# A change to a kernel

A Trainium2 kernel in raw Bass. Each change is traced through the code before it is run; then its result is given, and at the end why.

## The inputs

From the reference program:

~~~python
D_MODEL = 1024
BATCH = 1
SEQ = 128
DEPTH = 2
DEC_BATCH = 1
DEC_SEQ = 128
PAST_LEN = 128
GRID_W = 64
N_EVEN = (DEPTH + 1) // 2
N_ODD = DEPTH // 2
HEAD_DIM = 64
NAT_HEADS = 8
NAT_WIN_H = 8
NAT_WIN_W = 16
DIFF_HEADS = 4
NAT_WIDTH = NAT_HEADS * HEAD_DIM
DIFF_WIDTH = DIFF_HEADS * 2 * HEAD_DIM
EVEN_IN = 3 * NAT_WIDTH + 3 * DIFF_WIDTH
EVEN_OUT = NAT_WIDTH + DIFF_WIDTH
ROPE_THETA = 10000.0
Q_BLOCK = 128
DN_HEADS = 8
DN_DK = 128
DN_DV = 128
DN_QK_WIDTH = DN_HEADS * DN_DK
DN_WIDTH = DN_HEADS * DN_DV
DN_CONV_CH = 2 * DN_QK_WIDTH + DN_WIDTH
DN_CONV = 3
DN_CHUNK = 64
ODD_IN = DN_CONV_CH + 4 * DN_HEADS + DN_WIDTH
N_EXPERTS = 16
N_GROUPS = 4
EXPERTS_PER_GROUP = N_EXPERTS // N_GROUPS
TOP_K = 2
EXPERT_FF = 512
ALPHA = (2 * DEPTH) ** 0.25
BETA = (8 * DEPTH) ** -0.25
EPS = 1e-5
kernel_name = 'nat_diffattn_deltanet_moe_diffusion_step'
F32 = jnp.float32
~~~

The reference program's inputs, by name, type and shape:

~~~text
x_prompt: float32 [1, 128, 1024]
x_sample: float32 [1, 128, 1024]
cache_nat_k: float32 [1, 1, 128, 8, 64]
cache_nat_v: float32 [1, 1, 128, 8, 64]
cache_diff_k: float32 [1, 1, 128, 4, 2, 64]
cache_diff_v: float32 [1, 1, 128, 4, 128]
state_delta: float32 [1, 1, 2, 8, 128, 128]
c: float32 [1, 1024]
c_ctx: float32 [1024]
w_in_even: float32 [1, 1024, 3072]
w_out_even: float32 [1, 1024, 1024]
nat_bias: float32 [1, 8, 15, 31]
diff_lam: float32 [1, 4, 64]
diff_subln: float32 [1, 128]
w_in_odd: float32 [1, 1024, 4128]
conv_odd: float32 [1, 3, 3072]
a_log_odd: float32 [1, 2, 8]
dt_bias_odd: float32 [1, 2, 8]
onorm_odd: float32 [1, 128]
w_out_odd: float32 [1, 1024, 1024]
ada_w: float32 [2, 1024, 6144]
ada_b: float32 [2, 6144]
ln_g: float32 [2, 2, 1024]
ln_b: float32 [2, 2, 1024]
router_w: float32 [1024, 16]
router_b: float32 [16]
moe_wg: float32 [2, 16, 1024, 512]
moe_wu: float32 [2, 16, 1024, 512]
moe_wd: float32 [2, 16, 512, 1024]
~~~

## The kernel

This version passes the check below. Parts that the changes do not touch are left out, as marked.

~~~python
from contextlib import ExitStack
import math
import concourse.bass as bass
from concourse import mybir
P = 128
D = 1024
KC = D // P
T = 256
SLOT = 4096
RING = 6
DEPTH = 2
N_EXP = 16
FF = 512
FC = FF // P
HEADS = 8
# ... lines 16 to 22 stand in the diff
EPS = 1e-5
LEVELS = 7
BIG = 1e30
# ... lines 26 to 28 left out
AX = mybir.AxisListType.X
CONST_W = {}
_at = 0
for _n, _w in (("ident", 128), ("mean", 128), ("le", 128), ("gt", 128), ("ge", 128), ("lt", 128),
               ("level", LEVELS * 128), ("half", LEVELS * 128), ("iota", 128), ("tile4", 4), ("rank4", 4), ("rank16", 16)):
# ... lines 34 to 45 left out
def build_program(nc, slots, x_t, consts, even_consts, params, nat_kc, nat_vc, diff_kc, diff_vc, nat_bias, lam_in, state0,
                  y_out, nk_out, nv_out, dk_out, dv_out, st_out):
    ctx = ExitStack()
    with ctx:
# ... lines 50 to 52 left out
        res = sb("res", [P, KC, T])
        act_t = sb("act_t", [P, KC, T])
# ... lines 55 to 58 left out
        arena = sb("arena", [P, 17408])
        flags = ctx.enter_context(nc.sbuf_tensor("flags", [P, 2, N_EXP], mybir.dt.int32))
        ones = sb("ones", [P, 1])
        ada_prod = sb("ada_prod", [P, 512])
        bank = [ctx.enter_context(nc.psum_tensor(f"bank{i}", [P, 512], F32)) for i in range(8)]
        def c_(name):
            a, b = CONST_W[name]
            return cst[:, a:b]
# ... lines 67 to 72 left out
        ident = c_("ident")
        sems = {}
        def S(name):
            if name not in sems:
                sems[name] = ctx.enter_context(nc.semaphore(name))
            return sems[name]
        slot_full = [S(f"slot_full{k}") for k in range(RING)]
        slot_free = [S(f"slot_free{k}") for k in range(RING)]
        mod_v = mod[:, :].rearrange("p (l j c s) -> p l j c s", l=DEPTH, j=6, c=KC)
# ... lines 82 to 90 left out
        mod_g = take(48)
        mod_b = take(48)
        ln_scaled = take(128)
# ... lines 94 to 107 left out
        s_at[0] = phases_at
        sp_x, sp_a, sp_b, g_tok, beta, nbeta, egc, kdec = (take(32) for _ in range(8))
        negA = take(16)
# ... lines 111 to 117 stand in the diff
        def ar(n, reset=False):
            if reset:
                a_at[0] = 0
            a_at[0] += n
            assert a_at[0] <= 17408, a_at[0]
            return arena[:, a_at[0] - n:a_at[0]]
# ... lines 124 to 129 left out
        bias = ar(1024).rearrange("p (h n) -> p h n", h=8)
# ... lines 131 to 139 left out
        ys = arena[:, 0:4096].rearrange("p (t n) -> p t n", t=4)
        yt = ar(5120).rearrange("p (c n) -> p c n", c=KC)
        yt_flat = arena[:, 5120:10240]
# ... lines 143 to 150 left out
        y_tok = arena[:, 0:2048].rearrange("p (s n) -> p s n", s=2)
# ... lines 152 to 170 left out
        decay = [f.rearrange("p (u d h n) -> p u d h n", u=2, d=2, h=4) for f in (act_flat, dqkv[:, 0, 1024:3072])]
        def bcast(ap, n):
            return ap.unsqueeze(2).to_broadcast([ap.shape[0], ap.shape[1], n])
# ... lines 174 to 177 left out
            def link(self, ins):
                ins.then_inc(self.sem, 1)
                self.n += 1
                self.eng.wait_ge(self.sem, self.n)
# ... lines 182 to 185 left out
        def meet(eng, name):
            meet_n[name] = meet_n.get(name, 0) + 1
            eng.drain().then_inc(S("phase_done"), 1)
            eng.wait_ge(S("phase_done"), 4 * meet_n[name])
        def at_ring(n0, off=0):
            return (n0 + off) % RING, (n0 + off) // RING
        def wait_slot(eng, n0, off=0, turns=None):
            k, t = at_ring(n0, off)
            if turns is None:
                eng.wait_ge(slot_full[k], 16 * (t + 1))
            else:
                eng.wait_ge(slot_full[k], turns * 16 + 16 * (t + 1))
            return k
        def ada_wait(eng, job):
            eng.wait_ge(S("ada_by_dve"), job + 1)
            if job in POOL_JOBS:
                eng.wait_ge(S("ada_by_pool"), POOL_JOBS.index(job) + 1)
        def ada_part(eng, ch, streams, job, chunks=range(KC)):
            k, t = at_ring(ADA_SLOTS[job])
            w = ring[:, k, :].rearrange("p (c n) -> p c n", c=KC)
            if chunks[0] == 0:
                eng.wait_ge(slot_full[k], 16 * (t + 1))
# ... lines 208 to 225 left out
            if 1 in streams and chunks[-1] == KC - 1:
                ada_wait(eng, job)
                eng.sem_inc(slot_free[k], 1)
        def ada_dve(dve, ch, job, chunks=range(KC)):
            ada_part(dve, ch, (0,) if job in POOL_JOBS else (0, 1), job, chunks)
        def ada_pool(pool, ch, first, end):
            for job in range(first, end):
                if job in POOL_JOBS:
# ... lines 234 to 247 left out
        def fold_norm(dve, ch, site, l, j):
            sl = slice(site * 16, site * 16 + 16)
            shift, scale = (mod_v[:, l, j + i].rearrange("p c s -> p (c s)") for i in range(2))
            ch.link(dve.tensor_scalar(scale, scale, 1.0, None, ALU.add))
# ... lines 252 to 299 stand in the diff
        def one(i, n):
            return slice(n, n + 1) if i is None else bass.ds(2 * i + n, 1)
        def second_round(eng, i, n, layer, body, skipped=None):
            count = eng.value_load(flags[0:1, 0, one(i, n)], min_val=0, max_val=T)
            with eng.If(count > CAP):
                body(nth(i, n) * N_R2 + 16 * N_R2 * layer)
# ... lines 306 to 308 left out
        def first_slot(eng, i, n, most=2 * T):
            return eng.value_load(flags[0:1, 1, one(i, n)], min_val=0, max_val=most)
        def transposes(pe, bk, srcs):
            for j, src in enumerate(srcs):
                last = pe.transpose(bk[:, j * P:(j + 1) * P], src, ident)
            return last
        def moe_pe(pe, layer, n0):
            L = layer
            for s in range(2):
                for c in range(KC):
                    last = pe.matmul(bank[0][:, s * 16:s * 16 + 16], act_t[:, c, s * P:(s + 1) * P],
                                     p_("router")[:, c * 16:c * 16 + 16], start=(c == 0), stop=(c == KC - 1))
            last.then_inc(S("logits"), 1)
            for n in range(4):
                s, q = n // 2, n % 2
                transposes(pe, bank[2 + n], [act_t[:, 4 * q + j, s * P:(s + 1) * P] for j in range(4)])\
                    .then_inc(S("htok_done"), 1)
            pe.wait_ge(S("gates_ready"), L + 1)
# ... lines 327 to 333 left out
            pe.wait_ge(S("htok_copied"), 4 * (L + 1))
            pe.wait_ge(S("sel_ready"), 2 * (L + 1))
            for c in range(KC):
                if c >= 4:
                    pe.wait_ge(S("xg_copied"), c - 3 + 8 * L)
# ... lines 339 to 342 left out
            pe.wait_ge(S("gsel_ready"), 2 * (L + 1))
# ... lines 344 to 346 left out
            pe.wait_ge(S("xg_copied"), 8 * (L + 1))
            pe.wait_ge(S("gate_copied"), 2 * (L + 1))
            pe.wait_ge(S("flags_ready"), L + 1)
# ... lines 350 to 368 left out
            def gate_up(i, n):
# ... lines 370 to 372 left out
                pe.wait_ge(S("round2"), nth(i, n) * N_R2 + (N_R2 + 16 * N_R2 * L))
            def round2(i, n, base):
                at = first_slot(pe, i, n, 2 * T - CAP)
                if not (i is None and n == 0):
                    pe.wait_ge(S("he_ready"), nth(i, n) + 16 * L)
                gate_up_products(n, 1 - n % 2, bass.ds(at + CAP, P), None).then_inc(S("round2"), 1)
                wait_slot(pe, n0, 3 * n + 2, i)
                pe.wait_ge(S("y_copied"), 2 * nth(i, n) + (2 + 36 * L))
# ... lines 381 to 384 left out
            def down(i, n):
                wait_slot(pe, n0, 3 * n + 2, i)
                pe.wait_ge(S("he_ready"), nth(i, n) + (1 + 16 * L))
                pe.wait_ge(S("y_copied"), 2 * nth(i, n) + (2 + 36 * L))
# ... lines 389 to 399 left out
            pe.wait_ge(S("y_copied"), 36 * (L + 1))
            for n in range(8):
                t, q = n // 2, n % 2
                if n >= 4:
                    pe.wait_ge(S("ys_copied"), n - 3 + 8 * L)
                transposes(pe, bank[n % 4], [yt[:, 4 * q + j, t * P:(t + 1) * P] for j in range(4)])\
                    .then_inc(S("ys_done"), 1)
            pe.wait_ge(S("ys_copied"), 8 * (L + 1))
# ... lines 408 to 414 left out
        def moe_act(act, ch, layer, n0):
            L = layer
            act.wait_ge(S("logits"), L + 1)
            act.activation(scores, bank[0][:, 0:32], ACT.Exp, scale=-1.0).then_inc(S("sig_exp"), 1)
            for n in range(4):
                s, q = n // 2, n % 2
                act.wait_ge(S("htok_done"), 4 * L + n + 1)
                act.activation(h_tok[:, s, q * 512:(q + 1) * 512], bank[2 + n][:, :], ACT.Copy).then_inc(S("htok_copied"), 1)
            for c in range(KC):
                act.wait_ge(S("xg_done"), c + 1 + 8 * L)
                act.activation(xg[:, c, 0:512], bank[2 + c % 4][:, :], ACT.Copy).then_inc(S("xg_copied"), 1)
            for b in range(2):
                act.wait_ge(S("gate_done"), b + 1 + 2 * L)
                act.activation(gate_t[:, 2 * b:2 * b + 2, :], bank[6 + b][:, :].rearrange("p (t n) -> p t n", t=2), ACT.Copy)\
                    .then_inc(S("gate_copied"), 1)
            act.wait_ge(S("flags_ready"), L + 1)
            act.sem_inc(S("y_copied"), 4)
            def silu(i, n):
                act.wait_ge(S("gu_done"), nth(i, n) + (1 + 16 * L))
# ... lines 434 to 444 left out
                for m in range(2):
                    act.sem_inc(slot_free[at_ring(n0, 3 * n + m)[0]], 1)
            def y_copy(i, n):
                at = first_slot(act, i, n)
                act.wait_ge(S("y_copied"), 2 * nth(i, n) + (4 + 36 * L))
                for h in range(2):
                    act.wait_ge(S("y_done"), 2 * nth(i, n) + (h + 1 + 32 * L))
# ... lines 452 to 454 left out
                act.sem_inc(slot_free[at_ring(n0, 3 * n + 2)[0]], 1)
# ... lines 456 to 464 left out
            for n in range(8):
                act.wait_ge(S("ys_done"), n + 1 + 8 * L)
                act.activation(ys[:, n // 2, (n % 2) * 512:(n % 2 + 1) * 512], bank[n % 4][:, :], ACT.Copy)\
                    .then_inc(S("ys_copied"), 1)
        def moe_dve(dve, ch, layer, n0):
            L = layer
            j0 = 3
            ch.link(dve.memset(xg[:, :, 2 * T:2 * T + P], 0.0))
            dve.wait_ge(S("sig_exp"), L + 1)
# ... lines 474 to 483 left out
            dve.wait_ge(S("dve_par"), 2 * L + 2)
# ... lines 485 to 502 left out
            rv = r_a.rearrange("p (g k) -> p g k", k=4)
# ... lines 504 to 514 left out
            dve.tensor_tensor(gates.rearrange("p (s e) -> p s e", s=2), r_a.rearrange("p (s e) -> p s e", s=2),
                              bcast(w2[:, 4:6], 16), ALU.mult).then_inc(S("gates_ready"), 1)
            dve.wait_ge(S("gates_ready"), L + 1)
# ... lines 518 to 520 left out
            dve.wait_ge(S("rank_done"), L + 1)
# ... lines 522 to 539 left out
            for s in range(2):
                eq = [eq_a, eq_b]
                for k in range(2):
                    i4 = (2 * k + s) * 4
                    ch.link(dve.tensor_tensor(eq[k].rearrange("p (t n) -> p t n", t=4),
                                              c_("iota").unsqueeze(1).to_broadcast([P, 4, P]),
                                              bcast(place_t[:, i4:i4 + 4], P), ALU.is_equal))
# ... lines 547 to 550 left out
                dve.wait_ge(S("gsel_ready"), 2 * L + s + 1)
            def he_product(i, n):
# ... lines 553 to 555 left out
                if not (i is None and n == 0 and L == 0):
                    dve.wait_ge(S("round2"), nth(i, n) * N_R2 + 16 * N_R2 * L)
                second_round(dve, i, n, L, body, lambda: dve.sem_inc(S("round2"), N_R2))
                dve.wait_ge(S("silu_done"), nth(i, n) + (1 + 16 * L))
# ... lines 560 to 562 left out
            with dve.Fori(0, 7) as i:
                he_product(i, 1)
                he_product(i, 2)
# ... lines 566 to 578 stand in the diff
                w = ring[:, k, :].rearrange("p (c n) -> p c n", c=KC)
                for b in range(2):
                    for o in range(2):
                        m = 2 * b + o
                        for c in range(KC):
                            last = pe.matmul(bank[2 * q + b][:, o * T:(o + 1) * T], w[:, c, m * P:(m + 1) * P],
                                             act_t[:, c, :], start=(c == 0), stop=(c == KC - 1))
                    last.then_inc(S("mix_done"), 1)
        def out_dve(dve, ch, layer, n0):
# ... lines 588 to 601 stand in the diff
        def heads4(ap):
            return ap.rearrange("p (h n) -> p h n", h=4)
        def mask4(ap):
            return ap.unsqueeze(1).to_broadcast([P, 4, P])
        def level_mask(name, lv):
            return mask4(c_(name)[:, lv * P:(lv + 1) * P])
        def per_head(x, s, d, u):
            i = (s * 2 + d) * 8 + 4 * u
            return bcast(x[:, i:i + 4], P)
        def delta_pe(pe):
            def tr(i):
# ... lines 613 to 615 left out
                for s in range(2):
                    last = pe.transpose(bank[4 + i % 2][:, s * P:(s + 1) * P], conv_o[:, i % 3, s, :], ident)
                last.then_inc(S("tok_done"), 1)
            for i in range(24):
# ... lines 620 to 623 left out
                for c in range(KC):
                    last = pe.matmul(bank[i % 3][:, 0:T], w[:, c, (i % 4) * P:(i % 4 + 1) * P], act_t[:, c, :],
# ... lines 626 to 672 left out
            for s in range(2):
# ... lines 674 to 688 left out
                for u in range(2):
                    pe.wait_ge(S("xt0_ready"), 2 * s + u + 1)
                    transposes(pe, bank[4 * u], [sets[u]["XT"][:, j, :] for j in range(4)]).then_inc(S("x0_done"), 1)
# ... lines 692 to 765 left out
        def delta_act(act, ch):
            ab = ab_raw.rearrange("p (s n) -> p s n", s=2)
            for i in range(24):
# ... lines 769 to 773 left out
                act.activation(zpad[:, i % 3, :, 1:129], bank[i % 3][:, 0:T].rearrange("p (s n) -> p s n", s=2),
                               ACT.Copy).then_inc(S("z_copied"), 1)
                if i % 4 == 3:
                    act.sem_inc(slot_free[at_ring(OIN0, 2 * (i // 4))[0]], 1)
# ... lines 778 to 787 left out
                if i == 21:
                    act.wait_ge(S("qk_ss"), 1)
                    ch.link(act.activation(qk_ss, qk_ss, ACT.Ln))
                    act.activation(qk_ss, qk_ss, ACT.Exp, scale=-0.5).then_inc(S("qk_rs"), 1)
# ... lines 792 to 795 left out
            act.activation(sp_b, sp_b, ACT.Ln, bias=1.0).then_inc(S("sp_ln"), 1)
            act.activation(beta.rearrange("p (s n) -> p s n", s=2), ab[:, :, 16:32], ACT.Exp, scale=-1.0)\
               .then_inc(S("beta_exp"), 1)
            act.activation(negA, p_("a_log"), ACT.Exp).then_inc(S("a_exp"), 1)
# ... lines 800 to 804 left out
            for q in range(2):
                for s in range(2):
# ... lines 807 to 809 left out
                    if s == 1:
                        act.sem_inc(slot_free[at_ring(OIN0, 2 * (6 + q))[0]], 1)
# ... lines 812 to 819 left out
            for s in range(2):
                for u in range(2):
                    for d in range(2):
                        act.wait_ge(S("diff_done"), 4 * s + 2 * u + d + 1)
                        act.activation(decay[s][:, u, d], heads4(bank[4 * u + d][:, :]), ACT.Exp).then_inc(S("dt_ready"), 1)
                for u in range(2):
                    act.wait_ge(S("x0_done"), 2 * s + u + 1)
                    act.activation(sets[u]["X"], heads4(bank[4 * u][:, :]), ACT.Copy).then_inc(S("x0_copied"), 1)
                for lv in range(1, LEVELS):
                    for u in range(2):
                        act.wait_ge(S("ly_done"), lev(s, lv, u))
                        act.activation(sets[u]["Y"], heads4(bank[4 * u][:, :]), ACT.Copy).then_inc(S("ly_copied"), 1)
                if s == 0:
                    for u in range(2):
                        act.wait_ge(S("st_done"), u + 1)
                        for d in range(2):
                            if u == 1:
                                act.wait_ge(S(f"state_out{d}"), 16)
                            act.activation(st_stage[:, d], heads4(bank[4 * u + 3 * d][:, :]), ACT.Copy)\
                               .then_inc(S("st_ready"), 1)
            act.wait_ge(S("o_ss"), 1)
            ch.link(act.activation(o_ss, o_ss, ACT.Ln))
            act.activation(o_ss, o_ss, ACT.Exp, scale=-0.5).then_inc(S("o_rs"), 1)
            for s in range(2):
                for q in range(2):
                    act.wait_ge(S("dot_done"), 2 * s + q + 1)
                    act.activation(act_t[:, 4 * q:4 * q + 4, s * P:(s + 1) * P],
                                   bank[2 * s + q][:, :].rearrange("p (h n) -> p h n", h=4), ACT.Copy,
                                   scale=p_("onorm")).then_inc(S("dot_copied"), 1)
            act.wait_ge(S("dot_copied"), 4)
            act.sem_inc(S("dot_banks_free"), 1)
        def delta_pool(pool, ch):
            pool.memset(zpad, 0.0).then_inc(S("pad_zero"), 1)
            ada_pool(pool, ch, ADA_EVEN, N_ADA)
            for s in range(2):
                for u in range(2):
# ... lines 856 to 858 left out
                    elif u == 0:
                        pool.wait_ge(S("g_ready"), 1)
                    for d, name in enumerate(("LM", "Y")):
# ... lines 862 to 875 stand in the diff
                        w = sets[u]
                        if lv >= 2:
                            pool.wait_ge(S("ly_done"), lev(s, lv - 1, u))
                        pool.tensor_tensor(w["LM"], w["LT"], level_mask("level", lv), ALU.mult).then_inc(S("lm_ready"), 1)
                    for u in range(2):
# ... lines 881 to 886 left out
                        pool.tensor_tensor(decay[s][:, u, 1], w["XT"], level_mask("half", lv), ALU.mult)\
                            .then_inc(S("xtm_ready"), 1)
                for u in range(2):
                    pool.wait_ge(S("x_summed"), lev(s, LEVELS - 1, u))
                    pool.tensor_tensor(decay[s][:, u, 1], sets[u]["XT"], mask4(c_(DIRS[1][0])), ALU.mult)\
                        .then_inc(S("xt_backward"), 1)
                if s == 0:
                    pool.wait_ge(S("vn_done"), 2)
                    pool.dma_start(s0, state0).then_inc(S("s0_in"), 16)
                    for u in range(2):
                        w = sets[u]
                        pool.wait_ge(S("vn_ready"), u + 1)
                        ch.link(pool.tensor_tensor(w["LM"], w["X"], per_head(kdec, s, 0, u), ALU.mult))
                        pool.tensor_tensor(w["LT"], w["Y"], per_head(kdec, s, 1, u), ALU.mult).then_inc(S("kd_ready"), 1)
# ... lines 901 to 907 left out
        def delta_dve(dve, ch):
# ... lines 909 to 914 left out
            def qk_norm(n):
# ... lines 916 to 919 left out
                dve.tensor_tensor(qk, qk, bcast(qk_ss[:, h:h + 4], P), ALU.mult).then_inc(S("qk_ready"), 1)
            for i in range(24):
# ... lines 922 to 936 left out
                if i == 22:
                    dve.wait_ge(S("qk_rs"), 1)
                    rv = qk_ss.rearrange("p (s w h) -> p s w h", s=2, w=2)
# ... lines 940 to 950 left out
            ch.link(dve.tensor_tensor(xv, ab[:, :, 0:16], p_("dt_bias").unsqueeze(1).to_broadcast([P, 2, 16]), ALU.add))
# ... lines 952 to 958 left out
            dve.tensor_tensor(g_tok.rearrange("p (s n) -> p s n", s=2), sp_a.rearrange("p (s n) -> p s n", s=2),
                              negA.unsqueeze(1).to_broadcast([P, 2, 16]), ALU.mult).then_inc(S("g_ready"), 1)
# ... lines 961 to 969 left out
            def ps(i):
                return heads4(bank[i][:, :])
            for s in range(2):
                for u in range(2):
# ... lines 974 to 984 stand in the diff
                    dve.tensor_tensor(w["AT"][:, 1], decay[s][:, u, 1], ps(4 * u + 3), ALU.mult).then_inc(S("at_ready"), 1)
                for u in range(2):
                    dve.wait_ge(S("x0_copied"), 2 * s + u + 1)
                    dve.tensor_tensor(decay[s][:, u, 0], sets[u]["X"], level_mask("half", 1), ALU.mult)\
                        .then_inc(S("xm_ready"), 1)
                for lv in range(1, LEVELS):
                    for u in range(2):
                        w = sets[u]
                        dve.wait_ge(S("dx_done"), lev(s, lv, u))
                        if lv < LEVELS - 1:
                            ch.link(dve.tensor_tensor(w["X"], w["X"], ps(4 * u + 2), ALU.add))
                            dve.tensor_tensor(decay[s][:, u, 0], w["X"], level_mask("half", lv + 1), ALU.mult)\
                                .then_inc(S("xm_ready"), 1)
                        dve.tensor_tensor(w["XT"], w["XT"], ps(4 * u + 1), ALU.add).then_inc(S("x_summed"), 1)
                for u in range(2):
                    dve.wait_ge(S("x_summed"), lev(s, LEVELS - 1, u))
                    dve.tensor_tensor(decay[s][:, u, 0], sets[u]["XT"], mask4(c_(DIRS[0][0])), ALU.mult)\
                        .then_inc(S("xt_forward"), 1)
                if s == 1:
                    for u in range(2):
# ... lines 1005 to 1007 left out
                        ch.post(dve.tensor_tensor(w["LM"], ps(4 * u), per_head(egc, s, 0, u), ALU.mult))
                        ch.link(dve.tensor_tensor(w["LT"], ps(4 * u + 1), per_head(egc, s, 1, u), ALU.mult))
                        ch.link(dve.tensor_tensor(w["LM"], v, w["LM"], ALU.subtract))
                        dve.tensor_tensor(w["LT"], v, w["LT"], ALU.subtract).then_inc(S("rhs_ready"), 1)
# ... lines 1012 to 1018 left out
                for u in range(2):
                    w = sets[u]
                    dve.wait_ge(S("vn_done"), 2 * s + u + 1)
                    ch.link(dve.tensor_tensor(w["X"], ps(4 * u), per_head(beta, s, 0, u), ALU.mult))
                    dve.tensor_tensor(w["Y"], ps(4 * u + 1), per_head(beta, s, 1, u), ALU.mult).then_inc(S("vn_ready"), 1)
                for u in range(2):
                    oo = heads4(o_d[:, s, 512 * u:512 * u + 512])
                    dve.wait_ge(S("o_done"), 2 * s + u + 1)
                    if s == 0:
                        ch.link(dve.tensor_copy(oo, ps(4 * u + 2)))
                        dve.wait_ge(S("st_ready"), 2 * u + 2)
                        dve.sem_inc(S("set_end"), 1)
# ... lines 1031 to 1037 left out
            dve.tensor_scalar(o_ss, o_ss, 1.0 / P, EPS, ALU.mult, ALU.add).then_inc(S("o_ss"), 1)
# ... lines 1039 to 1046 left out
        def _(pe):
# ... lines 1048 to 1134 left out
            for g in range(4):
# ... lines 1136 to 1138 left out
                    pe.wait_ge(S("o_normed"), 1)
                for j in range(4):
                    last = pe.transpose(bank[g][:, j * P:(j + 1) * P], o_tok[:, s, kind * 512 + j * P:kind * 512 + (j + 1) * P], ident)
# ... lines 1142 to 1166 stand in the diff
            ch = Chain(act, "act_step")
            act.wait_ge(S("params_in"), 16)
# ... lines 1169 to 1174 stand in the diff
                q, s = n // 2, n % 2
                if q in (3, 4) and s == 1:
                    continue
                act.wait_ge(S("proj_done"), n + 1)
                dst = qkv[:, s, q * 512:(q + 1) * 512]
                act.activation(dst, bank[n % 4][:, :], ACT.Copy, scale=(0.125 if q in (0, 3) else 1.0))\
# ... lines 1181 to 1183 left out
                act.sem_inc(S("proj_copied"), 1)
                if s == 1:
                    act.sem_inc(slot_free[at_ring(EIN0, 2 * q)[0]], 1)
                if s == 0 and q in (1, 2, 4, 5):
                    act.sem_inc(S("kv_out_ready"), 1)
            for n in range(8):
                wi, s = n // 2, n % 2
                act.wait_ge(S("ht_done"), n + 1)
                act.activation(heads_t[:, wi, s], bank[4 + n % 2][:, :].rearrange("p (c n) -> p c n", c=4), ACT.Copy)\
# ... lines 1193 to 1206 left out
            for p in range(19):
                if p < 16:
# ... lines 1209 to 1212 left out
                    for j in range(2):
                        act.wait_ge(S("max_done"), 2 * p + j + 1)
                        act.activation(probs[:, p % 2, j, 0:nk], bank[p % 2 + 6 * j][:, 0:nk], ACT.Exp,
                                       bias=mx[:, 2 * p + j:2 * p + j + 1],
# ... lines 1217 to 1222 left out
            ch.link(act.activation(rms[:, 0:8], rms[:, 0:8], ACT.Ln))
            act.activation(rms[:, 0:8], rms[:, 0:8], ACT.Exp, scale=-0.5).then_inc(S("o_rms"), 1)
            for g in range(2):
                act.wait_ge(S("ot_done"), g + 1)
                act.activation(act_t[:, 0:4, g * P:(g + 1) * P], bank[g][:, :].rearrange("p (c n) -> p c n", c=4), ACT.Copy)\
                   .then_inc(S("ot_copied"), 1)
            for g in range(2):
# ... lines 1230 to 1254 stand in the diff
            dve.wait_ge(S("params_in"), 16)
            dve.memset(ones[:, :], 1.0).then_inc(S("ones_set"), 1)
            dve.wait_ge(S("cond_ready"), 1)
# ... lines 1258 to 1263 left out
            ch.link(dve.tensor_scalar(mod_v[:, 0, 1], mod_v[:, 0, 1], 1.0, None, ALU.add))
            for i, name in enumerate(("ln_g", "ln_b")):
                ch.link(dve.tensor_scalar(ln_scaled[:, 64 * i:64 * i + 48], p_(name)[:, 0:48], ALPHA, None, ALU.mult))
                ch.link(dve.tensor_copy(ln_scaled[:, 64 * i + 48:64 * i + 64], p_(name)[:, 48:64]))
            ch.link(dve.tensor_scalar(sub_g, p_("subln"), 1.0 - (0.8 - 0.6 * math.exp(0.0)), None, ALU.mult))
            dve.wait_ge(S("even_in"), 112)
            lamp = lam_p.rearrange("p (a b n) -> p a b n", a=2, b=2)
            ch.link(dve.tensor_tensor(rope_1[:, 0:128].rearrange("p (a n) -> p a n", a=2), lamp[:, :, 0], lamp[:, :, 1], ALU.mult))
# ... lines 1272 to 1280 stand in the diff
                if q >= 1:
                    ada_store(dve, ADA_FIRST + q - 1, bank[6])
                if q not in (3, 4):
# ... lines 1284 to 1286 left out
                src = bank[n % 4][:, :].rearrange("p (h a b n) -> p h a b n", h=8, a=2, b=2)
# ... lines 1288 to 1290 left out
                ch.link(dve.tensor_tensor(t1, bank[n % 4][:, :].rearrange("p (h n) -> p h n", h=8),
                                          ec_("rope_c").unsqueeze(1).to_broadcast([P, 8, 64]), ALU.mult))
                for b in range(2):
                    for a in range(2):
                        ch.link(dve.tensor_tensor(t2[:, :, a, b, :], src[:, :, a, 1 - b, :],
                                                  sn[:, a, b, :].unsqueeze(1).to_broadcast([P, 8, 16]), ALU.mult))
# ... lines 1297 to 1301 left out
                dve.sem_inc(S("proj_copied"), 1)
                dve.sem_inc(slot_free[at_ring(EIN0, 2 * q)[0]], 1)
# ... lines 1304 to 1314 left out
            for p in range(17):
# ... lines 1316 to 1330 left out
                if kind == 0:
                    dve.tensor_tensor(pb[:, :, 0:nk], pb[:, :, 0:nk], bcast(rs, nk), ALU.mult).then_inc(S("p_ready"), 1)
# ... lines 1333 to 1343 left out
            dve.tensor_scalar(rms[:, 0:8], rms[:, 0:8], 1.0 / P, EPS, ALU.mult, ALU.add).then_inc(S("o_ms"), 1)
            dve.wait_ge(S("o_rms"), 1)
            for s in range(2):
                oh = o_tok[:, s, 512:1024].rearrange("p (h n) -> p h n", h=4)
                ch.link(dve.tensor_tensor(oh, oh, bcast(rms[:, 4 * s:4 * s + 4], P), ALU.mult))
            dve.sem_inc(S("o_normed"), 1)
            dve.wait_ge(S("ada_stored"), ADA_EVEN)
# ... lines 1351 to 1369 stand in the diff
        def _(sp):
            sp.dma_start(par[:, :], params).then_inc(S("params_in"), 16)
            for k in range(RING):
                sp.dma_start(ring[:, k, :], slots[k]).then_inc(slot_full[k], 16)
                if k == ADA_FIRST - 1:
                    sp.dma_start(cst[:, :], consts).then_inc(S("consts_in"), 16)
            with sp.Fori(0, N_SLOTS // RING - 1) as turn:
                for k in range(RING):
                    sp.wait_ge(slot_free[k], turn + 1)
                    sp.dma_start(ring[:, k, :], slots[bass.ds(turn * RING + (RING + k), 1)].rearrange("a p n -> (a p) n")).then_inc(slot_full[k], 16)
        @block.gpsimd
# ... lines 1381 to 1386 stand in the diff
            ada_pool(pool, ch, 0, ADA_FIRST)
            pool.wait_ge(S("even_in"), 112)
            pool.wait_ge(S("consts_in"), 16)
            ch.link(pool.tensor_tensor(bias, bias, ec_("window").unsqueeze(1).to_broadcast([P, 8, P]), ALU.add))
            meet(pool, "pool")
            ada_pool(pool, ch, ADA_FIRST, ADA_PROJ)
            pool.wait_ge(S("kv_out_ready"), 4)
            for w, out in ((1, nk_out), (2, nv_out), (4, dk_out), (5, dv_out)):
                pool.dma_start(out, qkv[:, 0, w * 512:(w + 1) * 512]).then_inc(S("out_done"), 16)
# ... lines 1396 to 1413 stand in the diff
            pool.wait_ge(S("out_done"), 64 + 32)
def shape_constants():
    import numpy as np
# ... lines 1417 to 1419 left out
    out = {"ident": r == c, "mean": np.full((P, P), 1.0 / D), "le": r <= c, "gt": r > c, "ge": r >= c, "lt": r < c}
    out["level"] = np.concatenate([((r >> (k + 1)) == (c >> (k + 1))) & ((r >> k) % 2 != (c >> k) % 2)
                                   for k in range(LEVELS)], 1)
    out["half"] = np.concatenate([np.where((r >> k) % 2 == 0, r >= c, r <= c) for k in range(LEVELS)], 1)
# ... lines 1424 to 1505 left out
~~~

## The check

Each version is built for the chip and then run in the instruction-level simulator with its race detector on. The run must end, and the outputs must be finite and agree with the reference within bounds. A version can fail by a data race, a semaphore race, a deadlock, NaN or inf, wrong values, a read of memory that it has not written, or a refusal by the build. The simulator fills memory that was never written with NaN and refuses most reads of bytes that still belong to an earlier tile.

## Change 1, to the kernel above

~~~diff
--- before.py
+++ after.py
@@ -16,7 +16,7 @@
 EIN0, EOUT0, MOE0, OIN0, OOUT0, MOE1, N_SLOTS = 4, 22, 24, 72, 88, 90, 138
 ADA_SLOTS = (list(range(4)) + [EIN0 + 2 * q + 1 for q in range(6)] + [EIN0 + 12 + q for q in range(6)]
              + [OIN0 + 2 * q + 1 for q in range(8)])
-POOL_JOBS = (1, 5, 8, 10, 12, 14, 16, 18, 20, 22)
+POOL_JOBS = (5, 8, 10, 12, 14, 16, 18, 20, 22)
 ADA_FIRST, ADA_PROJ, ADA_EVEN, N_ADA = 4, 10, 16, 24
 CAP = 128
 ALPHA = (2 * DEPTH) ** 0.25
@@ -111,7 +111,7 @@
         qk_ss = take(32)
         o_ss = take(16)
         ab_raw = take(64)
-        rstd = arena[:, 0:T]
+        rstd = ada_prod[:, 0:T]
         o_d = sb("o_delta", [P, 2, 1024])
         ada_acc = o_d[:, :, :].rearrange("p b (s n) -> p b s n", s=2)
         a_at = [0]
@@ -252,48 +252,60 @@
             ch.link(dve.tensor_tensor(mod_g[:, sl], p_("ln_g")[:, sl], scale, ALU.mult))
             ch.link(dve.tensor_tensor(mod_b[:, sl], p_("ln_b")[:, sl], scale, ALU.mult))
             ch.link(dve.tensor_tensor(mod_b[:, sl], mod_b[:, sl], shift, ALU.add))
+        LN_BANKS = ((6, 7), (0, 1), (6, 7), (0, 1))
         def ln_pe(pe, site):
             for half, (name, src) in enumerate((("ln_mean", res), ("ln_var", act_t))):
-                if half == 1:
-                    pe.wait_ge(S("ln_sq"), site + 1)
                 for c in range(KC):
-                    last = pe.matmul(bank[6 + half][:, 0:T], c_("mean"), src[:, c, :], start=(c == 0), stop=(c == KC - 1))
+                    if half == 0 and c % 2 == 0:
+                        pe.wait_ge(S("res_ready"), 4 * site + c // 2 + 1)
+                    if half == 1 and c % 4 == 0:
+                        pe.wait_ge(S("ln_sq"), 2 * site + c // 4 + 1)
+                    last = pe.matmul(bank[LN_BANKS[site][half]][:, 0:T], c_("mean"), src[:, c, :], start=(c == 0), stop=(c == KC - 1))
                 last.then_inc(S(name), 1)
         def ln_act(act, ch, site):
-            act.wait_ge(S("ln_centred"), site + 1)
-            act.activation(act_t[:, :, :], res[:, :, :], ACT.Square).then_inc(S("ln_sq"), 1)
+            for h in range(2):
+                act.wait_ge(S("ln_centred"), 2 * site + h + 1)
+                act.activation(act_t[:, 4 * h:4 * h + 4, :], res[:, 4 * h:4 * h + 4, :], ACT.Square).then_inc(S("ln_sq"), 1)
             act.wait_ge(S("ln_eps"), site + 1)
-            t = rstd[:, 0:T]
-            ch.link(act.activation(t, t, ACT.Ln))
-            act.activation(t, t, ACT.Exp, scale=-0.5).then_inc(S("ln_rstd"), 1)
+            ch.link(act.activation(rstd, rstd, ACT.Ln))
+            act.activation(rstd, rstd, ACT.Exp, scale=-0.5).then_inc(S("ln_rstd"), 1)
+            if site < 3:
+                act.wait_ge(S("ln_norm"), 2 * site + 2)
+                for c in range(4, KC):
+                    for s in range(2):
+                        i = site * 16 + 2 * c + s
+                        last = act.activation(act_t[:, c, s * P:(s + 1) * P], res[:, c, s * P:(s + 1) * P], ACT.Identity,
+                                              scale=mod_g[:, i:i + 1], bias=mod_b[:, i:i + 1])
+                last.then_inc(S("ln_h"), 1)
         def ln_dve(dve, ch, site):
             dve.wait_ge(S("ln_mean"), site + 1)
-            mean = bank[6][:, 0:T].unsqueeze(1).to_broadcast([P, KC, T])
-            dve.tensor_tensor(res[:, :, :], res[:, :, :], mean, ALU.subtract).then_inc(S("ln_centred"), 1)
+            banks = [bank[b][:, 0:T] for b in LN_BANKS[site]]
+            halves = [res[:, 4 * h:4 * h + 4, :] for h in range(2)]
+            for h in range(2):
+                dve.tensor_tensor(halves[h], halves[h], banks[0].unsqueeze(1).to_broadcast([P, 4, T]),
+                                  ALU.subtract).then_inc(S("ln_centred"), 1)
             dve.wait_ge(S("ln_var"), site + 1)
-            t = rstd[:, 0:T]
-            dve.tensor_scalar(t, bank[7][:, 0:T], EPS, None, ALU.add).then_inc(S("ln_eps"), 1)
+            dve.tensor_scalar(rstd, banks[1], EPS, None, ALU.add).then_inc(S("ln_eps"), 1)
             dve.wait_ge(S("ln_rstd"), site + 1)
-            dve.wait_ge(S("ln_centred"), site + 1)
-            dve.tensor_tensor(res[:, :, :], res[:, :, :], t.unsqueeze(1).to_broadcast([P, KC, T]),
-                              ALU.mult).then_inc(S("ln_norm"), 1)
+            dve.wait_ge(S("ln_centred"), 2 * site + 2)
+            for h in (1, 0):
+                dve.tensor_tensor(halves[h], halves[h], rstd.unsqueeze(1).to_broadcast([P, 4, T]),
+                                  ALU.mult).then_inc(S("ln_norm"), 1)
             if site < 3:
-                dve.wait_ge(S("ln_norm"), site + 1)
-                rv = res[:, :, :].rearrange("p c (s n) -> p (c s) n", s=2)
-                av = act_t[:, :, :].rearrange("p c (s n) -> p (c s) n", s=2)
-                gm = mod_g[:, site * 16:site * 16 + 16]
-                bm = mod_b[:, site * 16:site * 16 + 16]
-                ch.link(dve.tensor_tensor(av, rv, bcast(gm, P), ALU.mult))
-                dve.tensor_tensor(av, av, bcast(bm, P), ALU.add).then_inc(S("ln_h"), 1)
-        def ln_pool(pool, ch, site):
-            pool.wait_ge(S("ln_norm"), site + 1)
+                dve.wait_ge(S("ln_norm"), 2 * site + 2)
+                rv = res[:, 0:4, :].rearrange("p c (s n) -> p (c s) n", s=2)
+                av = act_t[:, 0:4, :].rearrange("p c (s n) -> p (c s) n", s=2)
+                ch.link(dve.tensor_tensor(av, rv, bcast(mod_g[:, site * 16:site * 16 + 8], P), ALU.mult))
+                dve.tensor_tensor(av, av, bcast(mod_b[:, site * 16:site * 16 + 8], P), ALU.add).then_inc(S("ln_h"), 1)
+        def ln_pool(pool, site):
+            pool.wait_ge(S("ln_norm"), 2 * site + 2)
             if site < 3:
-                pool.wait_ge(S("ln_h"), site + 1)
+                pool.wait_ge(S("ln_h"), 2 * site + 2)
+            meet(pool, "pool")
             for c in range(KC):
                 i = site * 16 + 2 * c
-                last = pool.tensor_scalar(res[:, c, :], res[:, c, :], ln_scaled[:, 0 + i:i + 1],
-                                          ln_scaled[:, 64 + i:65 + i], ALU.mult, ALU.add)
-            ch.link(last)
+                pool.tensor_scalar(res[:, c, :], res[:, c, :], ln_scaled[:, 0 + i:i + 1],
+                                   ln_scaled[:, 64 + i:65 + i], ALU.mult, ALU.add).then_inc(S("res_scaled"), 1)
         N_R2 = 6
         def nth(i, n):
             return n if i is None else 2 * i + n
@@ -566,13 +578,15 @@
             he_product(None, 15)
             for b in range(4):
                 dve.wait_ge(S("moe_out"), b + 1 + 4 * L)
+                dve.wait_ge(S("res_scaled"), 2 * KC * L + 2 * b + 2)
                 for o in range(2):
                     for s in range(2):
                         c = 2 * b + o
                         r = res[:, c, s * P:(s + 1) * P]
                         last = dve.scalar_tensor_tensor(r, bank[4 + b][:, o * T + s * P:o * T + (s + 1) * P],
                                                         gate_col(layer, 5, c, s), r, ALU.mult, ALU.add)
-            ch.link(last)
+                last.then_inc(S("res_ready"), 1)
+            dve.wait_ge(S("res_ready"), 8 * L + 8)
         def out_pe(pe, layer, n0):
             for q in range(2):
                 k = wait_slot(pe, n0, q)
@@ -588,14 +602,17 @@
             for q in range(2):
                 for b in range(2):
                     dve.wait_ge(S("mix_done"), 4 * layer + 2 * q + b + 1)
+                    if layer == 1:
+                        dve.wait_ge(S("res_scaled"), KC + 4 * q + 2 * b + 2)
                     for o in range(2):
                         for s in range(2):
                             c = 4 * q + 2 * b + o
                             r = res[:, c, s * P:(s + 1) * P]
                             last = dve.scalar_tensor_tensor(r, bank[2 * q + b][:, o * T + s * P:o * T + (s + 1) * P],
                                                             gate_col(layer, 2, c, s), r, ALU.mult, ALU.add)
+                    last.then_inc(S("res_ready"), 1)
                 dve.sem_inc(slot_free[at_ring(n0, q)[0]], 1)
-            ch.link(last)
+            dve.wait_ge(S("res_ready"), 8 * layer + 4)
         DIRS = (("le", "gt"), ("ge", "lt"))
         def lev(s, lv, u):
             return s * 2 * (LEVELS - 1) + 2 * (lv - 1) + u + 1
@@ -862,14 +879,12 @@
                         pool.tensor_tensor(w[name], mask4(c_(DIRS[d][0])), per_head(g_tok, s, d, u), ALU.mult)\
                             .then_inc(S("gm_ready"), 1)
                 for u in range(2):
-                    for d in range(2):
-                        pool.wait_ge(S("dt_ready"), 4 * s + 2 * u + d + 1)
-                        pool.tensor_tensor(decay[s][:, u, d], decay[s][:, u, d], mask4(c_(DIRS[d][0])), ALU.mult)\
-                            .then_inc(S("dtm_ready"), 1)
+                    pool.wait_ge(S("dt_ready"), 4 * s + 2 * u + 1)
+                    pool.tensor_tensor(decay[s][:, u, 0], decay[s][:, u, 0], mask4(c_(DIRS[0][0])), ALU.mult)\
+                        .then_inc(S("dtm_ready"), 1)
                 for u in range(2):
                     w = sets[u]
-                    pool.wait_ge(S("lt_ready"), 2 * s + u + 1)
-                    ch.link(pool.tensor_tensor(w["XT"], w["LT"], level_mask("level", 0), ALU.mult))
+                    pool.wait_ge(S("lt_masked"), 2 * s + u + 1)
                     pool.tensor_tensor(w["XT"], w["XT"], mask4(ident), ALU.add).then_inc(S("xt0_ready"), 1)
                 for lv in range(1, LEVELS):
                     for u in range(2):
@@ -974,11 +989,14 @@
                     i = 2 * s + u
                     w = sets[u]
                     dve.wait_ge(S("kk_done"), i + 1)
-                    dve.wait_ge(S("dtm_ready"), 2 * i + 2)
+                    dve.wait_ge(S("dt_ready"), 2 * i + 2)
+                    ch.link(dve.tensor_tensor(decay[s][:, u, 1], decay[s][:, u, 1], mask4(c_(DIRS[1][0])), ALU.mult))
+                    dve.wait_ge(S("dtm_ready"), i + 1)
                     ch.post(dve.tensor_tensor(w["X"], decay[s][:, u, 0], per_head(nbeta, s, 0, u), ALU.mult))
                     ch.link(dve.tensor_tensor(w["XT"], decay[s][:, u, 1], per_head(nbeta, s, 1, u), ALU.mult))
                     ch.link(dve.tensor_tensor(w["X"], w["X"], w["XT"], ALU.add))
-                    dve.tensor_tensor(w["LT"], w["X"], ps(4 * u + 2), ALU.mult).then_inc(S("lt_ready"), 1)
+                    ch.link(dve.tensor_tensor(w["LT"], w["X"], ps(4 * u + 2), ALU.mult))
+                    dve.tensor_tensor(w["XT"], w["LT"], level_mask("level", 0), ALU.mult).then_inc(S("lt_masked"), 1)
                 for u in range(2):
                     w = sets[u]
                     ch.link(dve.tensor_tensor(w["AT"][:, 0], decay[s][:, u, 0], ps(4 * u + 3), ALU.mult))
@@ -1142,25 +1160,22 @@
                 last.then_inc(S("ot_done"), 1)
             pe.wait_ge(S("ot_copied"), 4)
             out_pe(pe, 0, EOUT0)
-            meet(pe, "pe")
             ln_pe(pe, 0)
             meet(pe, "pe")
             moe_pe(pe, 0, MOE0)
-            meet(pe, "pe")
             ln_pe(pe, 1)
             meet(pe, "pe")
             delta_pe(pe)
-            meet(pe, "pe")
             ln_pe(pe, 2)
             meet(pe, "pe")
             moe_pe(pe, 1, MOE1)
-            meet(pe, "pe")
             ln_pe(pe, 3)
             meet(pe, "pe")
             for s in range(2):
                 for q in range(2):
+                    pe.wait_ge(S("res_scaled"), 3 * KC + 4 * q + 4)
                     for j in range(4):
-                        last = pe.transpose(bank[2 * s + q][:, j * P:(j + 1) * P], res[:, 4 * q + j, s * P:(s + 1) * P], ident)
+                        last = pe.transpose(bank[2 * s + q + 2][:, j * P:(j + 1) * P], res[:, 4 * q + j, s * P:(s + 1) * P], ident)
                     last.then_inc(S("yt_done"), 1)
         @block.scalar
         def _(act):
@@ -1169,6 +1184,12 @@
             act.activation(cond_t, p_("cond"), ACT.Silu).then_inc(S("cond_ready"), 1)
             act.wait_ge(S("x_in"), 16)
             act.activation(res[:, :, :], act_t[:, :, :], ACT.Copy, scale=ALPHA).then_inc(S("alpha_x"), 1)
+            act.wait_ge(S("alpha_x"), 1)
+            act.wait_ge(S("first_mod"), 1)
+            for c in range(4, KC):
+                for s in range(2):
+                    a = act_t[:, c, s * P:(s + 1) * P]
+                    act.activation(a, a, ACT.Identity, scale=mod_v[:, 0, 1, c, s:s + 1], bias=mod_v[:, 0, 0, c, s:s + 1])
             meet(act, "act")
             act.activation(lam_w[:, 0:2], lam_w[:, 0:2], ACT.Exp).then_inc(S("lam_exp"), 1)
             for n in range(12):
@@ -1230,25 +1251,21 @@
                 act.wait_ge(S("ot_done"), g + 3)
                 act.activation(act_t[:, 4:8, g * P:(g + 1) * P], bank[2 + g][:, :].rearrange("p (c n) -> p c n", c=4),
                                ACT.Copy, scale=sub_g).then_inc(S("ot_copied"), 1)
-            meet(act, "act")
             ln_act(act, ch, 0)
             meet(act, "act")
             moe_act(act, ch, 0, MOE0)
-            meet(act, "act")
             ln_act(act, ch, 1)
             meet(act, "act")
             delta_act(act, ch)
-            meet(act, "act")
             ln_act(act, ch, 2)
             meet(act, "act")
             moe_act(act, ch, 1, MOE1)
-            meet(act, "act")
             ln_act(act, ch, 3)
             meet(act, "act")
             for g in range(4):
                 s, q = g // 2, g % 2
                 act.wait_ge(S("yt_done"), g + 1)
-                act.activation(y_tok[:, s, q * 512:(q + 1) * 512], bank[g][:, :], ACT.Copy).then_inc(S("y_ready"), 1)
+                act.activation(y_tok[:, s, q * 512:(q + 1) * 512], bank[g + 2][:, :], ACT.Copy).then_inc(S("y_ready"), 1)
         @block.vector
         def _(dve):
             ch = Chain(dve, "dve_step")
@@ -1272,9 +1289,10 @@
             ch.link(dve.tensor_reduce(lam_w[:, 0:2], rope_1[:, 0:128].rearrange("p (a n) -> p a n", a=2), AX, ALU.add))
             dve.wait_ge(S("x_in"), 16)
             dve.wait_ge(S("alpha_x"), 1)
-            av = act_t[:, :, :].rearrange("p c (s n) -> p (c s) n", s=2)
-            ch.link(dve.tensor_tensor(av, av, bcast(mod_v[:, 0, 1].rearrange("p c s -> p (c s)"), P), ALU.mult))
-            ch.link(dve.tensor_tensor(av, av, bcast(mod_v[:, 0, 0].rearrange("p c s -> p (c s)"), P), ALU.add))
+            dve.sem_inc(S("first_mod"), 1)
+            av = act_t[:, 0:4, :].rearrange("p c (s n) -> p (c s) n", s=2)
+            ch.link(dve.tensor_tensor(av, av, bcast(mod_v[:, 0, 1, 0:4].rearrange("p c s -> p (c s)"), P), ALU.mult))
+            ch.link(dve.tensor_tensor(av, av, bcast(mod_v[:, 0, 0, 0:4].rearrange("p c s -> p (c s)"), P), ALU.add))
             meet(dve, "dve")
             for q in range(6):
                 ada_dve(dve, ch, ADA_FIRST + q)
@@ -1351,19 +1369,15 @@
             fold_norm(dve, ch, 0, 0, 3)
             fold_norm(dve, ch, 1, 1, 0)
             out_dve(dve, ch, 0, EOUT0)
-            meet(dve, "dve")
             ln_dve(dve, ch, 0)
             meet(dve, "dve")
             moe_dve(dve, ch, 0, MOE0)
-            meet(dve, "dve")
             ln_dve(dve, ch, 1)
             meet(dve, "dve")
             delta_dve(dve, ch)
-            meet(dve, "dve")
             ln_dve(dve, ch, 2)
             meet(dve, "dve")
             moe_dve(dve, ch, 1, MOE1)
-            meet(dve, "dve")
             ln_dve(dve, ch, 3)
             meet(dve, "dve")
         @block.sync
@@ -1381,6 +1395,7 @@
         def _(pool):
             ch = Chain(pool, "pool_step")
             pool.dma_start(act_t[:, :, :], x_t).then_inc(S("x_in"), 16)
+            pool.wait_ge(slot_full[0], 16)
             for dst, src in ((nkc, nat_kc), (nvc, nat_vc), (dkc, diff_kc), (dvc, diff_vc), (bias, nat_bias), (lam_p, lam_in), (even_c, even_consts)):
                 pool.dma_start(dst, src).then_inc(S("even_in"), 16)
             pool.wait_ge(S("cond_ready"), 1)
@@ -1396,18 +1411,11 @@
             ada_pool(pool, ch, ADA_PROJ, ADA_EVEN)
             pool.wait_ge(S("out_done"), 64)
             meet(pool, "pool")
-            ln_pool(pool, ch, 0)
-            meet(pool, "pool")
-            meet(pool, "pool")
-            ln_pool(pool, ch, 1)
-            meet(pool, "pool")
+            ln_pool(pool, 0)
+            ln_pool(pool, 1)
             delta_pool(pool, ch)
-            meet(pool, "pool")
-            ln_pool(pool, ch, 2)
-            meet(pool, "pool")
-            meet(pool, "pool")
-            ln_pool(pool, ch, 3)
-            meet(pool, "pool")
+            ln_pool(pool, 2)
+            ln_pool(pool, 3)
             pool.wait_ge(S("y_ready"), 4)
             for s in range(2):
                 pool.dma_start(y_out[s], y_tok[:, s, :]).then_inc(S("out_done"), 16)
~~~

### Trace

1. Inventory, in diff order.
 - `POOL_JOBS` loses job 1, which moves that ada work to Vector alone.
 - `rstd` moves from `arena` to `ada_prod[:, 0:T]`.
 - `ln_pe/act/dve/pool` are split in halves. `LN_BANKS` is (6,7),(0,1),(6,7),(0,1). Semaphores are `res_ready`, `ln_sq`, `ln_centred`, `ln_norm`, `ln_h`, `res_scaled`. `ln_pool` now holds a `meet`.
 - `moe_dve` and `out_dve` increment `res_ready`; `moe_dve` and layer 1 of `out_dve` also wait on `res_scaled`.
 - Delta: the d=1 decay mask and the level 0 mask move from Pool to Vector, with `dtm_ready` halved and `lt_masked` new.
 - PE, Act and Vector bodies lose four meets each. The final transposes use banks 2 to 5.
 - Act modulates chunks 4..7 at the start, after `first_mod`.
 - Pool waits on `slot_full[0]` and its list of meets is rewritten.

2. `POOL_JOBS`. `ada_dve` picks streams `(0,)` for jobs in the tuple and `(0, 1)` otherwise, so job 1 gets both streams on Vector. `ada_wait` uses `POOL_JOBS.index(job)+1`, which renumbers with the tuple: job 5 now waits for 1. The body of `ada_pool` is left out, but it tests `if job in POOL_JOBS`. Nothing printed disagrees.

3. First modulation. Act waits `alpha_x` 1, then `first_mod` 1. Vector reaches `dve.sem_inc(S("first_mod"), 1)` after waited links over `mod_v` and after `alpha_x`. Act writes chunks 4..7 and Vector 0..3, so the bytes are disjoint. The operands are [P,1] fp32 in SBUF, which the Trainium skill's ScalarE page allows for scale and bias. Closed by those two waits.

4. Pool's `wait_ge(slot_full[0], 16)`. The load of slot 0 needs nothing before it. The second load of that slot needs `slot_free[0]` at 1, given by consumers that themselves waited for 16. No later increment can stand in for the first, and the wait ends.

5. `ln` at site 0. In `out_dve(0)` there are four groups (q,b), each incrementing `res_ready`: 1, 2, 3, 4. PE waits 1 at c=0, 2 at c=2, 3 at c=4, 4 at c=6, and group g covers chunks 2g, 2g+1. `ln_mean` becomes 1. Vector subtracts halves 0 and 1, `ln_centred` 1 and 2. Act squares each half, `ln_sq` 1 and 2; PE waits 1 at c=0 and 2 at c=4. `ln_var`, `ln_eps`, `ln_rstd` reach 1. Vector multiplies halves 1 then 0, giving `ln_norm` 2. Both Act and Vector wait 2 and write disjoint halves of `act_t`; `ln_h` reaches 2. Can Act's squares overwrite `act_t` while `out_pe` reads it? `ln_centred` follows `ln_mean`, and the skill's TensorE page says matmuls complete in program order, so the reads are over.

6. `rstd` in `ada_prod`. The users of `ada_prod` are in left-out lines. At site 0 Vector has passed `wait_ge(S("ada_stored"), ADA_EVEN)` first. What else touches it cannot be settled from print.

7. Meets. Each call adds 1 to `phase_done` and waits for 4 times its own count. Does every engine still make the same number? Vector, after the change: one after the first modulation, then after `ln_dve` 0, 1, 2, 3, five printed. Act: one after the first modulation, then four, five. Pool's body is fully printed: one after the `bias` add, one after `pool.wait_ge(S("out_done"), 64)`, kept as a context line, then one inside each of four `ln_pool` calls. That is six.

8. Could a left-out meet on the other engines even this out? Count the passing version. Pool: bias, out_done, then 2 + 1 + 1 + 2 + 1 = 7, total 9. Vector: 1 printed at the start plus 8 at the end, total 9. Act: 1 + 8 = 9. A hidden extra meet would make the last one wait for 40 with Pool giving only 9, so none is hidden. PE must also have had 9, eight of them printed, so 5 now. The removals are four on PE, Act and Vector, but net three on Pool (seven out, four in). The disagreement is real: 5, 5, 5, 6.

9. Run it. Meet 1: all four, `phase_done` 4. Meet 2: Pool arrives after the output DMAs, the others after `ln` site 0; the count reaches 8 and all pass. Pool enters `ln_pool(pool, 0)`: `ln_norm` 2 and `ln_h` 2 are met, then `meet` 3 raises `phase_done` to 9 and waits for 12. The others enter `moe_*` of layer 0; their third meet stands after `ln` site 1.

10. Do the others reach their third meet without Pool? In `moe_dve`, L=0, b=0: `dve.wait_ge(S("res_scaled"), 2 * KC * L + 2 * b + 2)` is a wait for 2. The only increment of `res_scaled` is in the loop of `ln_pool`, after its `meet`. Pool has not got there, so `res_scaled` is 0. Vector stops at b=0, before any `res_ready` of site 1. PE in `ln_pe(1)` waits `res_ready` 4 * 1 + 0 + 1 = 5 and sees 4. Act in `ln_act(1)` waits `ln_centred` 3 and sees 2. `phase_done` stays at 9, and Pool waits for 12. The cycle is closed on every schedule.

11. The remaining places, briefly. Delta would have `dtm_ready` at i+1 per u, with Pool incrementing once per u, which agrees; `lt_masked` is 2s+u+1 and agrees. In the final transposes PE waits `res_scaled` 24+4q+4 per half, consistent with eight per site. Banks 2..5 match `bank[g + 2]` on Act. None of this is reached.

12. Weighing. Up to meet 2 the printed waits order every new access; the one open point is the left-out users of `ada_prod`, only a possible fault. The extra Pool meet is certain: Pool at `phase_done` 12 and Vector at `res_scaled` 2 wait for each other in the first MoE layer. The expected failure is a deadlock.

Verdict before the run: it deadlocks (chance of passing: 3 in 100).

### Result

The version deadlocked.

~~~text
DeadlockException: Deadlock detected!
simulate(): machine quiescent with 64 timeline(s) still parked — deadlock:
  core 0 I-2207: parked on SemWait { wait: SyncWait { sync_type: semaphore, id: 136, ant_name: Some("res_ready"), wait_mode: sem_ge_imm, wait_value: Some(5), wait_reg: None }, receive_overhead_ns: 29 }
  core 0 I-5659: parked on SemWait { wait: SyncWait { sync_type: semaphore, id: 215, ant_name: Some("ln_centred"), wait_mode: sem_ge_imm, wait_value: Some(3), wait_reg: None }, receive_overhead_ns: 8 }
[cut]
~~~

## Trying a fix

Steps 7 to 10 found this fault: `res_ready` parked at 5 is PE's wait in `ln_pe(1)`, and `ln_centred` at 3 is Act's in `ln_act(1)`. Pool needs five meets; the kept one before `ln_pool(pool, 0)` is surplus, since that call's meet also follows `out_done` 64.

~~~diff
--- before.py
+++ after.py
@@ -1411,5 +1411,4 @@
             ada_pool(pool, ch, ADA_PROJ, ADA_EVEN)
             pool.wait_ge(S("out_done"), 64)
-            meet(pool, "pool")
             ln_pool(pool, 0)
             ln_pool(pool, 1)
~~~

Every engine now makes five meets, and Pool's second pairs with the others' meet after site 0, so `res_scaled` can rise during the MoE. Arena reuse still follows `out_done` 64, and `rstd` no longer lies in the arena. The counts of `res_ready` and `res_scaled` agree at all sites. What remains is a race in code the deadlock hid, most likely over `ada_prod`, a PSUM bank or a left-out count; that keeps the odds short of certain. Chance of passing: 84 in 100.

The patched version passed the check.

The run confirms that the extra Pool meet was the fault and that no second fault lay behind it in the simulator; the patched version was not run on a chip. The patch cures the fault and gives up nothing that the change set out to do: the wait for `out_done` 64 stays, ahead of the meet in `ln_pool(pool, 0)`. PE's first meet stands in left-out lines, so its total of five rests on step 8.

## Why change 1 failed

`meet` makes an engine add 1 to `phase_done` and wait for 4 times its own count, so all four engines must make equally many calls, and calls with the same number must be able to wait for each other. Before the change each engine made nine, and no `res_scaled` wait stood between them. After it Pool made six and the others five: Pool's third call stood before its first increment of `res_scaled`, and Vector needed eight of those increments to go on to its own third call. The printed messages show the waits of PE and Act that follow from this; those of Pool and Vector are not among the lines printed. The Trainium skill's page on debugging hangs lists unsatisfiable semaphore waits as a cause of hangs, so a chip would hang too (not run).

The trace in hindsight. The trace's forecast of a deadlock was right, and steps 7 to 10 decided it. Step 2 rested on the left-out body of `ada_pool`, and step 6 on left-out users of `ada_prod`. PE's fifth meet was inferred in step 8. Step 1 is wrong to say that `ln_pool` is split in halves: it still runs over all chunks in one loop, and now increments `res_scaled` once for each chunk. The patched version keeps the new `POOL_JOBS`, `rstd` in `ada_prod` and the final banks, so the simulator accepted them; this says nothing of a chip.

To carry over. When a change removes or moves calls of a counted all-engine barrier, count the calls on each engine and pair them in order, and check that no increment that another engine needs to reach its call number k stands, on the engine that gives it, behind that engine's own call number k or a later one.
